# A change to a kernel

A Trainium2 kernel in raw Bass. Each change is traced through the code before it is run; then its result is given, and at the end why.

## The inputs

From the reference program:

~~~python
D_MODEL = 2048
BATCH = 1
SEQ = 512
DEPTH = 2
GRID_W = 64
CTX_LEN = 256
HEAD_DIM = 128
HALF_DIM = HEAD_DIM // 2
AXIS_FREQS = HEAD_DIM // 4
ROPE_THETA = 10000.0
N_HEADS_A = 8
N_KV_A = 2
N_HEADS_B = 8
N_KV_B = 2
G_A = N_HEADS_A // N_KV_A
G_B = N_HEADS_B // N_KV_B
Q_BLOCK = 128
WINDOW = 128
BAND = Q_BLOCK + 2 * WINDOW
ATTN_SCALE = HEAD_DIM ** -0.5
NEG_INF = -1e30
Q_W = (N_HEADS_A + N_HEADS_B) * HEAD_DIM
KV_A_W = N_KV_A * HEAD_DIM
KV_B_W = N_KV_B * HEAD_DIM
KV_W = 2 * KV_A_W + 2 * KV_B_W
ATTN_WIDTH = Q_W
EVEN_IN = Q_W + KV_W + ATTN_WIDTH
POOL_WIDTH = D_MODEL
POOL_SIZES = (2, 4, 8, 16)
N_POOL_GROUPS = len(POOL_SIZES)
POOL_GROUP = POOL_WIDTH // N_POOL_GROUPS
ODD_IN = 2 * POOL_WIDTH
EPS = 1e-6
N_EVEN = (DEPTH + 1) // 2
N_ODD = DEPTH // 2
DEPTH_2 = 1
SB_HEADS = D_MODEL // (2 * HEAD_DIM)
RET_HEADS = D_MODEL // (2 * HEAD_DIM)
SB_WIDTH = SB_HEADS * HEAD_DIM
RET_WIDTH = RET_HEADS * HEAD_DIM
MIX_WIDTH = SB_WIDTH + RET_WIDTH
RET_CHUNK = 128
def setup_inputs(seed=0):
    out = dict(first_inputs(seed))
    for name, value in second_inputs(seed + 1).items():
        if name != "x":
            out[name + "_2"] = value
    return out
def setup_inputs(seed=0):
    import zlib
    import numpy as np
    out = dict(_drawn_inputs(seed))
    spreads = {}
    factors = {'ev_pre_g': 2.772,
     'ev_post_g': 3.002,
     'ev_q_norm': 8.0,
     'ev_k_norm': 8.0,
     'ev_sink': 8.0,
     'od_post_g': 3.659,
     'norm_gain_2': 4.48,
     'sb_q_gain_2': 8.0,
     'sb_k_gain_2': 8.0,
     'ret_norm_gain_2': 8.0}
    for name, (base, spread) in spreads.items():
        noise = np.random.default_rng([zlib.crc32(name.encode()), seed]).standard_normal(out[name].shape)
        drawn = base * np.exp(spread * noise) if base else spread * noise
        out[name] = __import__('jax').numpy.asarray(drawn.astype(out[name].dtype))
    for name, factor in factors.items():
        out[name] = (out[name] * factor).astype(out[name].dtype)
    return out
~~~

## The kernel

This version passes the check below. Parts that the changes do not touch are left out, as marked.

~~~python
from contextlib import ExitStack
import concourse.bass as bass
from concourse import mybir
F32 = mybir.dt.float32
F32R = mybir.dt.float32r
ALU = mybir.AluOpType
ACT = mybir.ActivationFunctionType
AX_X = mybir.AxisListType.X
P = 128
D = 2048
KT = 16
SEQ = 512
CTX = 256
EPS = 1e-6
# ... lines 15 to 31 left out
    def up(self, *keys, by=1):
        self.n += by
        for k in keys:
            self.value[k] = self.n
        return self.sem, by
class Count:
    def then_inc(self, sem, by):
        return self
# ... lines 40 to 46 left out
    def wait_ge(self, sig, key):
        if self.real:
            v = sig.value[key]
            if v > self.past.get(sig.sem.name, 0):
                self.o.wait_ge(sig.sem, v)
                self.past[sig.sem.name] = v
# ... lines 53 to 55 left out
def build(nc, ctx, T, out):
# ... lines 57 to 61 left out
    def place(name, shape, dt, at=None):
# ... lines 63 to 71 left out
    HLO, _ = place("HLO", [P, KT, SEQ], F32R)
    Y, y0 = place("Y", [P, KT, SEQ], F32)
    CT, _ = place("CT", [P, KT, CTX], F32, y0)
    CLO, _ = place("CLO", [P, KT, CTX], F32R, y0)
    CHI, _ = place("CHI", [P, KT, CTX], F32R, y0 + 4 * KT * CTX)
    XN = [place(f"XN{i}", [P, D], F32, h0 + 4 * i * D)[0] for i in range(6)]
    LATE = [place(f"LATE{i}", [P, 4, 256], F32, h0 + 4 * SEQ * (KT + 8 + 2 * i))[0] for i in range(4)]
    NR, NS = 3, 3
# ... lines 80 to 85 left out
    SQ2 = [place(f"SQ{i}", [P, SEQ], F32)[0] for i in range(2)]
    TM, _ = place("TM", [P, SEQ], F32)
    TY, _ = place("TY", [P, SEQ], F32)
    TT_, _ = place("TT", [P, SEQ], F32)
    DUMP, _ = place("DUMP", [P, D], F32, d0)
    RB, _ = place("RB", [P, 6, P], F32, d0 - 2048)
    IDN, _ = place("IDN", [P, P], F32)
    ONE, _ = place("ONE", [P, P], F32)
    CS, _ = place("CS", [P, SEQ], F32)
    SN, _ = place("SN", [P, SEQ], F32)
    MK, _ = place("MK", [P, 3, P], F32)
    COL, _ = place("COL", [P, 304], F32)
    MOD, _ = place("MOD", [P, 3, 48], F32)
    MODX, _ = place("MODX", [P, 32], F32)
    SC, _ = place("SC", [P, 48], F32)
    SM, _ = place("SM", [P, 64], F32)
    s0 = top[0]
    room = end - 32 - s0
    def scratch(name, shape, dt, off):
        size = 4
        for s in shape[1:]:
            size *= s
        assert off + size <= room, (name, off, size, room)
        return place(name, shape, dt, s0 + off)[0]
    K1 = 1024
# ... lines 111 to 114 left out
    PT = scratch("PT", [P, 6, SEQ], F32, 30 * K1)
    QR = scratch("QR", [P, 2, SEQ], F32, 42 * K1)
    MORE = [scratch(f"MORE{i}", [P, 4, 256], F32, 32 * K1 + i * 4 * K1) for i in range(2)]
# ... lines 118 to 124 stand in the diff
    PLO = scratch("PLO", [P, 4, SEQ], F32R, 26112 + 8192)
    RC = scratch("RC", [P, SEQ], F32, 26112 + 16384)
    Q2 = [scratch(f"Q2{i}", [P, 2, SEQ], F32, i * 4 * K1) for i in range(2)]
# ... lines 128 to 134 left out
    WB = [scratch(f"WB{i}", [P, SEQ], F32, 38 * K1 + i * 2 * K1) for i in range(2)]
    TA = [scratch(f"TA{i}", [P, SEQ], F32, 42 * K1 + i * 2 * K1) for i in range(2)]
    TRIR = scratch("TRIR", [P, P], F32R, 46 * K1)
# ... lines 138 to 143 stand in the diff
    G = [[bank("G0"), bank("G1")], [bank("G2"), bank("G3")]]
    S = bank("S", 1024)
    TB = bank("TB")
    OB = bank("OB")
# ... lines 148 to 151 left out
    par, sel, cst, rope, tri, spill, rcd, dkd = map(sig, ("par", "sel", "cst", "rope", "tri", "spill", "rc", "dk"))
    xnd = [sig(f"xn{i}") for i in range(6)]
    back = [sig(f"back{i}") for i in range(4)]
    outd = [sig(f"out{i}") for i in range(4)]
    sigs = raw + mraw + [par, sel, cst, rope, tri, spill, rcd, dkd] + xnd + back + outd
    def on_chip(*names):
        made = [sig(n) for n in names]
        sigs.extend(made)
        return made
    p_col, p_xt, p_stat, p_row, p_cols, p_gemm, p_red, p_score, p_turn, p_pv = on_chip(
        "p_col", "p_xt", "p_stat", "p_row", "p_cols", "p_gemm", "p_red", "p_score", "p_turn", "p_pv")
    p_z, p_cum, p_sv, p_out = on_chip("p_z", "p_cum", "p_sv", "p_out")
    a_intro, a_whi, a_xt, a_sq, a_rs, a_row, a_h, a_ev, a_exp, a_turn, a_silu, a_sqy = on_chip(
        "a_intro", "a_whi", "a_xt", "a_sq", "a_rs", "a_row", "a_h", "a_ev", "a_exp", "a_turn", "a_silu", "a_sqy")
    a_ph, a_st, a_out, a_sum = on_chip("a_ph", "a_st", "a_out", "a_sum")
# ... lines 167 to 174 stand in the diff
    def f(t):
        return t.bitcast(F32)
    def weight(w, n0, nk=KT, k0=0):
        return [w[(k0 + c) * P:(k0 + c + 4) * P, n0:n0 + 256].rearrange("(t p) n -> p t n", p=P)
                for c in range(0, nk, 4)]
    def out_units(w):
        a, b = weight(w, 0), weight(w, 256)
        return [a[:3] + b[:3] + a[3:] + b[3:]] + [weight(w, 256 * i) for i in range(2, 8)]
# ... lines 183 to 202 stand in the diff
    chunks = [c for u in units for c in u]
    first_chunk = [0]
    for u in units:
# ... lines 206 to 216 left out
        last_in[slot] = i
    mod_jobs = ([("ev", T["ev_mod_w"][0], nb, 0, 0, 160) for nb in range(16, 24)]
                + [("od", T["od_mod_w"][0], nb, 1, 0, 208) for nb in range(24)]
# ... lines 220 to 226 stand in the diff
        return h >= 8
    def kv_of(h):
        return h // 4 if h < 8 else 2 + (h - 8) // 4
    def score_jobs(h, qt):
# ... lines 231 to 234 left out
        lo = 512 - n * P
# ... lines 236 to 238 left out
    def make_plan():
        todo = []
        background = []
        gates = [[], []]
        at = {"load": 0, "split": 0, "use": 0, "unit": 0, "pair": 0}
# ... lines 244 to 246 left out
        def put(*stage):
            todo.append(stage)
# ... lines 249 to 252 left out
        def split_next():
            put("split", at["split"])
            at["split"] += 1
            load_next()
        def step(gens):
            for g in list(gens):
                if next(g, False) is False and g in background:
                    background.remove(g)
        def finish(g):
            if g in background:
                for _ in g:
                    pass
                background.remove(g)
# ... lines 266 to 272 stand in the diff
            at["pair"] += n // 8 + 1
            for c in range(n):
                i = at["use"]
                at["use"] += 1
                while at["split"] <= i:
                    split_next()
# ... lines 279 to 287 stand in the diff
                for nt in range(2):
# ... lines 289 to 295 stand in the diff
            def work(u, i, c, last):
                uu, k0 = TWO[c]
                pair = (first + uu) % 2
                if c == 3:
                    gated(pair)
                if c == 6:
# ... lines 302 to 308 stand in the diff
            def work(u, i, c, last):
                for t in range(tiles):
# ... lines 311 to 339 left out
        mods = mod_stream()
# ... lines 341 to 406 left out
        for nt in range(2):
# ... lines 408 to 410 left out
        task = chain([norm_rope(("k", 0), True), norm_rope(("kc", 0), True),
                      norm_rope(("k", 1), True), norm_rope(("kc", 1), True)])
        background.append(task)
        u, pair = gemm("hc", 1)
        finish(task)
        for nt in range(2):
            put("k_copy", 1, nt, pair, u)
        task = chain([norm_rope(("k", 2), False), norm_rope(("k", 3), False)])
        background.append(task)
        pair = at["pair"] % 2
# ... lines 421 to 472 left out
        task = None
        for p in range(8):
# ... lines 475 to 481 left out
            task = pair_task(p)
            background.append(task)
        h_unit = u
        def project_out(layer, h_unit):
# ... lines 486 to 492 left out
            for k in range(12):
                put("y_split", layer, k, h_unit)
            u, first = gemm_two(layer, tail)
# ... lines 496 to 524 stand in the diff
                yield
        need_mods(7)
# ... lines 527 to 533 stand in the diff
            yield
            yield
# ... lines 536 to 547 left out
        def pool_product(g):
            mix_last[g] = at["unit"] + 1
            for uu in range(2):
                u, pair = gemm("p", g)
                for nt in range(2):
                    gated(0)
                    gated(1)
# ... lines 555 to 567 stand in the diff
            for uu in range(2):
                u, pair = gemm("h", 2)
                silu(2, 4 * g + 2 * uu, pair, u)
        h_unit = u
        finish(task)
        pool_product(3)
        need_mods(8 + 23)
# ... lines 575 to 581 stand in the diff
            while events:
                for stage in events.pop(t, []):
# ... lines 584 to 612 left out
        def ret_task(n):
# ... lines 614 to 632 left out
                events.setdefault(t + 15, []).append(("rt_norm", h))
            for _ in timed(events):
# ... lines 635 to 644 stand in the diff
            for i in range(2):
                put("v3_copy", n, i, pair, u)
            if task is not None:
                finish(task)
            task = sb_task(n) if n < 4 else ret_task(n)
# ... lines 650 to 652 left out
        h_unit = u
        need_mods(8 + 24 + 23)
        project_out(3, h_unit)
        for _ in write_out(3):
# ... lines 657 to 661 left out
        what, n = key
# ... lines 663 to 679 left out
    def operand(kind, layer, k):
        if kind == "p":
            return PHI[:, k, :], PLO[:, k, :], (v_pool, (layer, "lo", 3))
        if kind == "y":
            return HHI[:, k, :], HLO[:, k, :], (v_ysp, (layer, k))
        return HHI[:, k, :], HLO[:, k, :], ((v_h, ("x", k)) if layer == 1 else (v_tile, (layer, k)))
# ... lines 686 to 688 left out
        lo, hi, cur, sh = 1, 544, 1, 1
        for _ in range(level):
# ... lines 691 to 721 left out
    def pool_program(e):
        def add(o, a, b):
            return e.o.tensor_tensor(o, a, b, ADD)
        def scratch_free(layer):
            if layer == 1:
                e.wait_ge(p_pv, 15)
            elif layer == 2:
                e.wait_ge(p_gemm, ("mix", 3))
                e.wait_ge(v_pool, (3, "lo", 3))
            else:
                e.wait_ge(p_sv, (15, "end"))
                e.wait_ge(v_gate, (3, 15))
# ... lines 734 to 737 left out
        for stage, *a in plan:
            if stage == "x_spill":
                q, i = a
                e.wait_ge(p_row, i)
                if q == 0:
                    e.wait_ge(a_xt, (5, 3))
                    e.wait_ge(v_xt, (5, 2))
                e.o.dma_start(XS.ap()[:, 4 * q:4 * q + 4, :], XR[:, 4 * q:4 * q + 4, :]).then_inc(
                    *spill.up((1, q), *([1] if q == 3 else []), by=16))
            elif stage == "x_back":
                layer, q = a
                scratch_free(layer)
# ... lines 750 to 765 stand in the diff
                    e.wait_ge(v_ux, (layer, k, 1))
# ... lines 767 to 786 stand in the diff
            elif stage == "pool_level":
                g, level = a
                cur, nxt, lo, hi, sh = level_of(g, level)
                if level:
                    e.wait_ge(g_pool, (g, level - 1))
                else:
                    e.wait_ge(v_pool, (g, "pairs"))
# ... lines 794 to 822 left out
    def act_program(e):
        sq = [None, None]
        chain = None
        ls = [None, None]
        cum = None
        def af(o, i, fn, bias=0.0, scale=1.0):
            return e.o.activation(o, i, fn, bias=bias, scale=scale)
        def cp(o, i, scale=1.0):
            return e.o.activation(o, i, ACT.Copy, scale=scale)
        def rstd(key, stat, n, bank, count):
            e.wait_ge(p_stat, stat)
            e.wait_ge(v_intro, "eps")
            if chain:
                e.wait_ge(*chain)
            af(TY[:, 0:n], bank, ACT.Ln, SM[:, 50:51], 1.0 / count).then_inc(*a_rs.up((key, 1)))
            e.wait_ge(a_rs, (key, 1))
            af(TY[:, 0:n], TY[:, 0:n], ACT.Exp, 0.0, -0.5).then_inc(*a_rs.up((key, 2)))
# ... lines 840 to 852 left out
        for stage, *a in plan:
# ... lines 854 to 975 left out
            elif stage == "silu_b":
                layer, k, pair, nt, u = a
                e.wait_ge(v_silu, (layer, k, "log"))
                af(SQ2[0][:, :], SQ2[0][:, :], ACT.Exp).then_inc(*a_silu.up((layer, k, 4)))
            elif stage == "y_split":
                layer, k, hu = a
                e.wait_ge(v_gate, (layer, k))
                e.wait_ge(p_gemm, (hu, 1))
                cp(HHI[:, k, :], Y[:, k, :]).then_inc(*a_h.up(("y", layer, k)))
            elif stage == "o_copy":
# ... lines 986 to 1018 stand in the diff
                    e.wait_ge(v_tile, (layer, k, "scaled"))
                    e.wait_ge(p_gemm, (hu, 1))
# ... lines 1021 to 1030 stand in the diff
                cp(UP[0][:, j, 16:528], G[pair][nt][:, :]).then_inc(*a_ev.up(("u", g, j)))
            elif stage == "pool_split":
                g, j = a
                e.wait_ge(v_pool, (g, "mean"))
                if g:
                    e.wait_ge(p_gemm, ("mix", g - 1))
                cp(PHI[:, j, :], UP[pooled_in(g)][:, j, 16:528]).then_inc(*a_ph.up((g, j)))
            elif stage == "tables3":
                e.wait_ge(tri, "sb")
                cp(TRIR[:, :], MK[:, 0, :]).then_inc(*a_intro.up("tri"))
# ... lines 1041 to 1048 stand in the diff
                    *a_ev.up((what + "3", 2 * n + nt)))
            elif stage == "v3_copy":
                n, i, pair, u = a
                e.wait_ge(p_gemm, (u, 1))
                if n >= 2:
                    e.wait_ge(p_sv, (2 * n - 3, "end"))
                cp(V2[n % 2][:, 2 * i:2 * i + 2, :], G[pair][i][:, :].rearrange("p (t n) -> p t n", t=2)).then_inc(
                    *a_ev.up(("v3", n, i)))
            elif stage == "turn3":
                (what, h), half = a
                chain = v_nr, ((what + "3", h), "end" if half else "cross")
# ... lines 1060 to 1112 left out
    def dve_program(e):
        sq = [None, None]
        turned = None
        def tt(o, a, b, op):
            return e.o.tensor_tensor(o, a, b, op)
        def ts(o, a, s1, s2, op0, op1=None):
            return e.o.tensor_scalar(o, a, s1, s2, op0, op1) if op1 else e.o.tensor_scalar(o, a, s1, None, op0)
        def stt(o, a, s, b, op0, op1):
            return e.o.scalar_tensor_tensor(out=o, in0=a, scalar=s, in1=b, op0=op0, op1=op1)
        def rstd(key, n, bank, count):
            t, y = TT_[:, 0:n], TY[:, 0:n]
            e.wait_ge(a_rs, (key, 1))
            ts(TM[:, 0:n], bank, 1.0 / count, EPS, MUL, ADD).then_inc(*v_rs.up((key, 1)))
            e.wait_ge(a_rs, (key, 2))
            tt(t, y, y, MUL).then_inc(*v_rs.up((key, 2)))
            e.wait_ge(v_rs, (key, 2))
            stt(t, t, -0.5, TM[:, 0:n], MUL, MUL).then_inc(*v_rs.up((key, 3)))
            e.wait_ge(v_rs, (key, 3))
            stt(y, t, 1.5, y, ADD, MUL).then_inc(*v_rs.up((key, 4)))
# ... lines 1132 to 1145 left out
        for stage, *a in plan:
# ... lines 1147 to 1154 left out
            elif stage == "x_rstd":
                m, y, t, r = RS[:, 12:18], RS[:, 6:12], RS[:, 18:24], RS[:, 24:30]
                e.wait_ge(a_sum, 5)
                ts(m, RS[:, 0:6], 1.0 / D, EPS, MUL, ADD).then_inc(*v_rs.up(("in", 1)))
                e.wait_ge(a_rs, ("in", 2))
                tt(t, y, y, MUL).then_inc(*v_rs.up(("in", 2)))
                e.wait_ge(v_rs, ("in", 2))
                stt(t, t, -0.5, m, MUL, MUL).then_inc(*v_rs.up(("in", 3)))
# ... lines 1163 to 1168 stand in the diff
                e.wait_ge(p_xt, "cast")
                e.o.tensor_copy(TY[:, :], TB[:, :]).then_inc(*v_xt.up("cast"))
            elif stage == "row_cols":
# ... lines 1172 to 1335 left out
            elif stage == "y_split":
                layer, k, hu = a
                e.wait_ge(a_h, ("y", layer, k))
                tt(HLO[:, k, :], Y[:, k, :], f(HHI[:, k, :]), SUB).then_inc(*v_ysp.up((layer, k)))
            elif stage == "o_copy":
                layer, k, pair, nt, u, done = a
                if layer == 3:
                    e.wait_ge(p_gemm, done)
                    e.wait_ge(v_mod, 55)
                    e.wait_ge(v_ysp, (3, 15))
# ... lines 1346 to 1384 stand in the diff
                    e.wait_ge(a_h, ("t", layer, j))
                    stt(HLO[:, j, :], SQ2[j % 2][:, :], MOD[:, layer - 1, j:j + 1], f(HHI[:, j, :]), ADD,
                        SUB).then_inc(*v_tile.up((layer, j)))
                    sq[j % 2] = v_tile, (layer, j)
            elif stage == "pool_first":
                g, = a
                e.wait_ge(a_ev, ("u", g, 3))
# ... lines 1392 to 1499 left out
            elif stage == "x_out":
                q, i = a
                if i % 2:
# ... lines 1503 to 1507 left out
                    e.o.tensor_copy(XO[i][:, :], OB[:, :]).then_inc(*v_out.up((q, i)))
    def pe_program(e):
        tb, ob = (v_intro, "sink"), None
        gf = [[None, None], [None, None]]
        sf = [None, None]
        def mm(o, l, r, start, stop):
# ... lines 1514 to 1519 stand in the diff
            return mm(o, wl, hi, False, stop)
        e.wait_ge(cst, "cst")
# ... lines 1522 to 1526 left out
        for stage, *a in plan:
# ... lines 1528 to 1604 left out
            elif stage == "mm":
# ... lines 1606 to 1609 left out
                for j in (2 * jj, 2 * jj + 1):
# ... lines 1611 to 1616 left out
                    if kind == "hc":
                        e.wait_ge(v_h, ("c", k))
                        if k == 0 and nt == 0:
                            e.wait_ge(*ob)
                        t = split_mm(OB[:, nt * CTX:(nt + 1) * CTX], wh[:, j, cols], wl[:, j, cols], CHI[:, k, :],
                                     CLO[:, k, :], k == 0 and nt == 0, last and j == 3)
                    if j == 3 and (nt or last):
                        named = ([i] if nt else []) + ([(u, nt)] if last else [])
                        if kind == "p" and nt and u == mix_last[layer]:
# ... lines 1626 to 1638 stand in the diff
                    t = split_mm(G[pair][nt][:, :], wh[:, j, cols], wl[:, j, cols], hi, lo, k == 0, k == 15)
                    if k == 15 or nt and j == 3:
                        t.then_inc(*p_gemm.up(*([i] if nt and j == 3 else []),
                                              *([(u, "two", uu, nt)] if k == 15 else [])))
            elif stage == "mt":
# ... lines 1644 to 1648 left out
                for j in range(4):
                    k = 4 * c + j
                    if t_ < 4:
                        cols = slice(t_ * P, t_ * P + P)
                        hi, lo = HHI[:, k, cols], HLO[:, k, cols]
                        ready, key = operand("h", layer, k)[2]
                    else:
                        cols = slice((t_ - 4) * P, (t_ - 4) * P + P)
                        hi, lo = CHI[:, k, cols], CLO[:, k, cols]
# ... lines 1658 to 1710 left out
            elif stage == "turn":
# ... lines 1712 to 1719 left out
                if part:
                    ob = a_turn, (h, qt, part)
                else:
                    tb = a_turn, (h, qt, part)
# ... lines 1724 to 1733 left out
            elif stage == "gate":
                ob = v_gate, (1, a[0])
            elif stage == "silu_b":
                layer, k, pair, nt, u = a
                gf[pair][nt] = v_silu, (layer, k)
            elif stage == "o_copy":
# ... lines 1740 to 1775 stand in the diff
                gf[pair][i] = a_ev, ("v3", n, i)
            elif stage in ("st_z", "rt_z"):
                h, kt = a
                c0, b, i = kt * P, h // 2 % 2, h % 2
                e.wait_ge(*sf[kt % 2])
# ... lines 1781 to 1861 left out
    sq = np.stack([np.eye(P), np.ones((P, P))]).astype(f4)
# ... lines 1863 to 1905 left out
~~~

## The check

Each version is built for the chip and then run in the instruction-level simulator with its race detector on. The run must end, and the outputs must be finite and agree with the reference within bounds. A version can fail by a data race, a semaphore race, a deadlock, NaN or inf, wrong values, a read of memory that it has not written, or a refusal by the build. The simulator fills memory that was never written with NaN and refuses most reads of bytes that still belong to an earlier tile. The race detector takes semaphore waits and drains, with what follows from them, as order. Queue order serves between TensorE's matmuls and transposes, except in the row-tile case below; on another engine it does not order a compute instruction's write after an earlier compute instruction's read, whatever the distance. It also counts as data races, when nothing orders them, two engines on one PSUM bank and 32-partition quadrant, reads included; two matmuls from different row tiles of one tiling mode into one bank and quadrant; and two Pool instructions in which different Q7 cores both read or both write the same 16 partitions, the cores being counted from each operand's start partition. A wait on an engine's compute instruction covers its earlier compute instructions. Most reads of SBUF or PSUM bytes last written under another tensor's name are refused, padding included.

## Change 1, to the kernel above

~~~diff
--- before.py
+++ after.py
@@ -118,7 +118,9 @@
     ROW = [scratch(f"ROW{i}", [P, 256], F32, 40 * K1 + i * K1) for i in range(2)]
     RS = scratch("RS", [P, 32], F32, 44 * K1)
     SC32 = scratch("SC32", [P, KT, 32], F32, 42 * K1)
-    SACC = scratch("SACC", [P, SEQ], F32, 44 * K1)
+    YSQ = [scratch(f"YSQ{i}", [P, SEQ], F32, 32 * K1 + i * 2 * K1) for i in range(2)]
+    XY = [scratch(f"XY{i}", [P, SEQ], F32, 36 * K1 + i * 2 * K1) for i in range(2)]
+    SUMS = [scratch(f"SUM{i}", [P, SEQ], F32, 40 * K1 + i * 2 * K1) for i in range(3)]
     XR = scratch("XR", [P, KT, SEQ], F32, 0)
     UP = [scratch(f"UP{i}", [P, 4, 544], F32, i * 8704) for i in range(3)]
     PHI = scratch("PHI", [P, 4, SEQ], F32R, 26112)
@@ -138,6 +140,8 @@
     ONER = scratch("ONER", [P, P], F32R, 46 * K1 + 512)
     XO = [scratch(f"XO{i}", [P, SEQ], F32, 32 * K1 + i * 2 * K1) for i in range(4)]
     LS2 = [LS, LSB]
+    SQ4 = SQ2 + [TM, TT_]
+    ROOT1, ROOT2, NORM2 = COL[:, 12:16], COL[:, 32:36], COL[:, 36:40]
     OFF = {3: 0, 2: 128, 1: 384, 0: 768}
     def bank(name, n=512):
         return ctx.enter_context(nc.psum_tensor(name, [P, n], F32))
@@ -167,8 +171,8 @@
     v_intro, v_wlo, v_xt, v_rs, v_xn, v_cols, v_h, v_acc, v_mod, v_nr, v_sm, v_gate, v_silu = on_chip(
         "v_intro", "v_wlo", "v_xt", "v_rs", "v_xn", "v_cols", "v_h", "v_acc", "v_mod", "v_nr", "v_sm", "v_gate",
         "v_silu")
-    v_ysp, v_ux, v_tile, v_pool, v_res, v_st, v_out = on_chip(
-        "v_ysp", "v_ux", "v_tile", "v_pool", "v_res", "v_st", "v_out")
+    v_ysp, v_ux, v_tile, v_pool, v_res, v_st, v_out, v_xy = on_chip(
+        "v_ysp", "v_ux", "v_tile", "v_pool", "v_res", "v_st", "v_out", "v_xy")
     g_sum, g_ux, g_pad, g_pool = on_chip("g_sum", "g_ux", "g_pad", "g_pool")
     XS = nc.dram_tensor("x_spill", [P, KT, SEQ], F32)
     MUL, ADD, SUB, MAX, MIN = ALU.mult, ALU.add, ALU.subtract, ALU.max, ALU.min
@@ -183,20 +187,26 @@
     def pool_units(g):
         return [weight(T["od_pool_w"][0, g], 0, 4), weight(T["od_pool_w"][0, g], 256, 4)]
     ev_w, od_w, w2 = T["ev_w_in"][0], T["od_w_in"][0], T["w_in_2"][0]
-    first_k, first_v = weight(ev_w, 2048), weight(ev_w, 2304)
-    units = [[c for kv in zip(first_k, first_v) for c in kv], weight(ev_w, 2560), weight(ev_w, 2816)]
+    def both(w, n0, n1):
+        return [c for two in zip(weight(w, n0), weight(w, n1)) for c in two]
+    units = [both(ev_w, 2048, 2304), weight(ev_w, 2560), weight(ev_w, 2816)]
     for p in range(8):
         units += [weight(ev_w, 3072 + 256 * p), weight(ev_w, 256 * p)]
     units += out_units(T["ev_w_out"][0])
     for g in range(4):
-        units += [weight(od_w, 512 * g), weight(od_w, 512 * g + 256)]
-        if g:
+        if g == 0:
+            units += [both(od_w, 0, 256)]
+        else:
+            units += [weight(od_w, 512 * g), weight(od_w, 512 * g + 256)]
             units += pool_units(g - 1)
         units += [weight(od_w, 2048 + 512 * g), weight(od_w, 2048 + 512 * g + 256)]
     units += pool_units(3)
     units += out_units(T["od_w_out"][0])
     for p in range(4):
-        units += [weight(w2, 1024 * i + 256 * p) for i in range(4)]
+        if p == 0:
+            units += [both(w2, 0, 1024), weight(w2, 2048), weight(w2, 3072)]
+        else:
+            units += [weight(w2, 1024 * i + 256 * p) for i in range(4)]
     for p in range(4):
         units += [weight(w2, 4096 + 1024 * i + 256 * p) for i in range(4)]
     units += out_units(T["w_out_2"][0])
@@ -220,7 +230,7 @@
                 + [("w2", T["w_ada_2"][0], nb, 2, 32, 256) for nb in range(24)])
     TWO = [(0, 0), (0, 4), (0, 8), (1, 0), (1, 4), (1, 8), (0, 12), (1, 12)]
     def added_by_pool(k):
-        return (k % 8 in (0, 2, 4, 6, 7) or k % 4 == 1) and k < 14
+        return k > 1
     def x_done(layer, k):
         return (g_ux, (layer, k)) if added_by_pool(k) else (v_ux, (layer, k, 2))
     def banded(h):
@@ -266,7 +276,7 @@
         def gated(pair):
             while gates[pair]:
                 finish(gates[pair].pop())
-        def unit(work):
+        def unit(work, quiet=False):
             u = at["unit"]
             at["unit"] += 1
             n = len(units[u])
@@ -279,9 +289,10 @@
                 work(u, i, c, c == n - 1)
                 while at["split"] < min(i + NS, len(chunks)):
                     split_next()
-                step([mods])
+                if not (quiet and c >= n - 2):
+                    step([mods])
             return u
-        def gemm(kind, layer):
+        def gemm(kind, layer, quiet=False):
             pair = at["pair"] % 2
             gated(pair)
             def work(u, i, c, last):
@@ -289,7 +300,28 @@
                     for jj in range(2):
                         put("mm", kind, layer, u, i, c, nt, jj, pair, last)
                         step(background)
-            return unit(work), pair
+            return unit(work, quiet), pair
+        def gemm_dual(layer, tiles):
+            first = at["pair"] % 2
+            gated(0)
+            gated(1)
+            u = at["unit"]
+            at["unit"] += 1
+            at["pair"] += 2
+            for c in range(8):
+                i = at["use"]
+                at["use"] += 1
+                while at["split"] <= i:
+                    split_next()
+                for jj in range(2):
+                    for nt in range(2):
+                        put("mm2", "h", layer, u, i, c % 2, c // 2 * 4, nt, jj, (first + c) % 2)
+                    next(tiles, None)
+                while at["split"] < min(i + NS, len(chunks)):
+                    split_next()
+            for _ in tiles:
+                pass
+            return u, first
         def gemm_two(layer, tail):
             first = at["pair"] % 2
             gated(first)
@@ -302,7 +334,7 @@
                     tail()
                 for nt in range(2):
                     for jj in range(2):
-                        put("mm2", layer, u, i, uu, k0, nt, jj, pair)
+                        put("mm2", "y", layer, u, i, uu, k0, nt, jj, pair)
                         step(background)
             return unit(work), first
         def gemm_tok(layer, tiles, pair):
@@ -496,29 +528,47 @@
             for uu in range(2):
                 for nt in range(2):
                     put("o_copy", layer, 2 * uu + nt, (first + uu) % 2, nt, u, (u, "two", uu, nt))
+            more = products(layer, range(4), 3)
             for uu in range(2, 8):
-                if layer == 3 and uu % 2 == 0:
-                    background.append(write_out(uu // 2 - 1))
-                u, pair = gemm("y", layer)
+                if layer == 3:
+                    if uu % 2 == 0:
+                        background.append(write_out(uu // 2 - 1))
+                else:
+                    background.append(more)
+                u, pair = gemm("y", layer, uu == 7 and layer < 3)
+                finish(more)
                 for nt in range(2):
-                    put("o_copy", layer, 2 * uu + nt, pair, nt, u, (u, nt))
-            if layer < 3:
-                put("o_rstd", layer)
+                    k = 2 * uu + nt
+                    put("o_copy", layer, k, pair, nt, u, (u, nt))
+                    if layer < 3 and k >= 14:
+                        put("o_more", layer, k)
+                more = products(layer, (2 * uu, 2 * uu + 1), 3)
             return u
+        def products(layer, tiles, apart):
+            for k in tiles:
+                for _ in range(apart):
+                    yield
+                put("o_more", layer, k)
+                if k == 13:
+                    for _ in range(7):
+                        yield
+                    put("o_sums", layer)
         def next_layer(layer, h_unit):
-            for k in range(0, KT, 2):
-                for k2 in ([0, 1, 2, 3] if k == 0 else [k + 2, k + 3] if k + 2 < KT else []):
-                    put("x_add", layer - 1, k2)
-                put("x_square", layer, k)
-            put("x_keep", layer)
-            put("h_rstd", layer)
-            def rest():
-                for k in range(5, KT + 1):
+            put("o_rstd", layer - 1)
+            put("n_rstd", layer)
+            put("x_add", layer - 1, 0)
+            put("x_add", layer - 1, 1)
+            put("x_add", layer - 1, 2)
+            def tiles():
+                for k in range(KT + 1):
+                    if k + 3 < KT:
+                        put("x_add", layer - 1, k + 3)
+                        if k % 4 == 0:
+                            put("x_keep", layer, k // 4)
                     put("tile", layer, k, h_unit)
-                    yield
-            for k in range(5):
-                put("tile", layer, k, h_unit)
-            background.append(rest())
+                    if k > 3:
+                        yield
+            return gemm_dual(layer, tiles())
         def write_out(q):
             for i in range(4):
                 put("x_out", q, i)
@@ -527,7 +577,7 @@
         put("gate_gain", 1)
         h_unit = project_out(1, h_unit)
         need_mods(8 + 15)
-        next_layer(2, h_unit)
+        first_unit = next_layer(2, h_unit)
         put("pads")
         def pool_group(g):
             put("pool_first", g)
@@ -555,13 +605,17 @@
                     put("mix_gate", g, 2 * uu + nt, pair, nt, u)
         task = None
         for g in range(4):
-            for uu in range(2):
-                u, pair = gemm("h", 2)
-                if task is not None:
+            if g == 0:
+                u, first = first_unit
+                for uu in range(2):
+                    for nt in range(2):
+                        put("u_copy", 0, 2 * uu + nt, (first + uu) % 2, nt, (u, "two", uu, nt))
+            else:
+                for uu in range(2):
+                    u, pair = gemm("h", 2)
                     finish(task)
-                for nt in range(2):
-                    put("u_copy", g, 2 * uu + nt, pair, nt, u)
-            if g:
+                    for nt in range(2):
+                        put("u_copy", g, 2 * uu + nt, pair, nt, (u, nt))
                 pool_product(g - 1)
             task = pool_group(g)
             background.append(task)
@@ -575,7 +629,7 @@
         put("gate_gain", 2)
         h_unit = project_out(2, h_unit)
         need_mods(8 + 24 + 15)
-        next_layer(3, h_unit)
+        first_unit = next_layer(3, h_unit)
         put("tables3")
         def timed(events):
             t = 0
@@ -635,10 +689,15 @@
                 yield
         task = None
         for n in range(8):
-            for what in "qk":
-                u, pair = gemm("h", 3)
-                for nt in range(2):
-                    put("qk_copy", what, n, nt, pair, u)
+            for x, what in enumerate("qk"):
+                if n == 0:
+                    u, first = first_unit
+                    for nt in range(2):
+                        put("qk_copy", what, n, nt, (first + x) % 2, (u, "two", x, nt))
+                else:
+                    u, pair = gemm("h", 3)
+                    for nt in range(2):
+                        put("qk_copy", what, n, nt, pair, (u, nt))
             pair = at["pair"] % 2
             gated(pair)
             u = gemm_tok(3, 4, pair)
@@ -750,16 +809,20 @@
                 e.wait_ge(spill, layer)
                 e.o.dma_start(XR[:, 4 * q:4 * q + 4, :], XS.ap()[:, 4 * q:4 * q + 4, :]).then_inc(
                     *back[q].up(layer, by=16))
-            elif stage == "o_copy":
-                layer, k, pair, nt, u, done = a
-                if layer < 3 and k < 14:
-                    e.wait_ge(a_sqy, (layer, k))
-                    if k == 0:
-                        scratch_free(layer)
-                        e.o.tensor_copy(SACC[:, :], SQ2[0][:, :]).then_inc(*g_sum.up((layer, k)))
-                    else:
-                        e.wait_ge(g_sum, (layer, k - 1))
-                        add(SACC[:, :], SACC[:, :], SQ2[nt][:, :]).then_inc(*g_sum.up((layer, k)))
+            elif stage == "o_more":
+                layer, k = a
+                if 0 < k < 14:
+                    scratch_free(layer)
+                    for x, (name, ready, key) in enumerate((("y", a_sqy, (layer, k)), ("b", v_xy, (layer, k)),
+                                                            ("c", a_sq, ("e", layer, k)))):
+                        tile = (SQ4[k % 4], XY[k % 2], YSQ[k % 2])[x]
+                        e.wait_ge(ready, key)
+                        if k == 1:
+                            old = (SQ4[0], XY[0], YSQ[0])[x]
+                        else:
+                            old = SUMS[x]
+                            e.wait_ge(g_sum, (layer, k - 1, name))
+                        add(SUMS[x][:, :], old[:, :], tile[:, :]).then_inc(*g_sum.up((layer, k, name)))
             elif stage == "x_add":
                 layer, k = a
                 if added_by_pool(k):
@@ -767,20 +830,21 @@
                     e.wait_ge(back[k // 4], layer)
                     add(Y[:, k, :], Y[:, k, :], XR[:, k, :]).then_inc(*g_ux.up((layer, k)))
             elif stage == "x_keep":
-                layer, = a
-                e.wait_ge(g_ux, (layer - 1, 13))
-                e.wait_ge(v_ux, (layer - 1, 15, 2))
-                for q in range(4):
-                    e.wait_ge(back[q], layer - 1)
-                e.o.dma_start(XS.ap(), Y[:, :, :]).then_inc(*spill.up(layer, by=16))
+                layer, q = a
+                e.wait_ge(g_ux, (layer - 1, 4 * q + 3))
+                if q == 0:
+                    e.wait_ge(v_ux, (layer - 1, 1, 2))
+                e.wait_ge(back[q], layer - 1)
+                e.o.dma_start(XS.ap()[:, 4 * q:4 * q + 4, :], Y[:, 4 * q:4 * q + 4, :]).then_inc(
+                    *spill.up((layer, q), *([layer] if q == 3 else []), by=16))
             elif stage == "pads":
-                e.wait_ge(g_ux, (1, 13))
-                e.wait_ge(v_ux, (1, 15, 2))
+                e.wait_ge(g_ux, (1, 15))
+                e.wait_ge(v_ux, (1, 1, 2))
                 for i in range(3):
                     e.o.memset(UP[i][:, :, :], 0.0).then_inc(*g_pad.up(i))
             elif stage == "pool_first":
                 g, = a
-                e.wait_ge(v_ux, (1, 15, 2))
+                e.wait_ge(g_ux, (1, 15))
                 if g:
                     e.wait_ge(v_pool, (g - 1, "rc"))
                 e.o.dma_start(RC[:, :], T["t_rcnt"][g]).then_inc(*rcd.up(g, by=16))
@@ -986,33 +1050,49 @@
                 layer, k, pair, nt, u, done = a
                 if layer < 3:
                     e.wait_ge(p_gemm, done)
-                    e.wait_ge(*sq[nt])
-                    af(SQ2[nt][:, :], G[pair][nt][:, :], ACT.Square).then_inc(*a_sqy.up((layer, k)))
-                    sq[nt] = (g_sum, (layer, k)) if k < 14 else (p_stat, ("o", layer, k))
+                    if k >= 4:
+                        e.wait_ge(g_sum, (layer, max(k - 4, 1), "y"))
+                    elif k < 2:
+                        e.wait_ge(*sq[k])
+                    else:
+                        e.wait_ge(v_ysp, (layer, 15))
+                    af(SQ4[k % 4][:, :], G[pair][nt][:, :], ACT.Square).then_inc(*a_sqy.up((layer, k)))
+                    if k % 4 < 2:
+                        sq[k % 4] = g_sum, (layer, max(k, 1), "y")
                     e.wait_ge(v_ysp, (layer, 15))
                     e.wait_ge(v_intro, ("gate", layer))
                     cp(Y[:, k, :], G[pair][nt][:, :], MOD[:, layer - 1, 32 + k:33 + k]).then_inc(
                         *a_ev.up(("o", layer, k)))
+            elif stage == "o_more":
+                layer, k = a
+                e.wait_ge(a_ev, ("o", layer, k))
+                if k >= 2:
+                    e.wait_ge(g_sum, (layer, max(k - 2, 1), "c"))
+                elif layer == 1:
+                    e.wait_ge(p_pv, 15)
+                else:
+                    e.wait_ge(p_gemm, ("mix", 3))
+                    e.wait_ge(v_pool, (3, "lo", 3))
+                af(YSQ[k % 2][:, :], Y[:, k, :], ACT.Square).then_inc(*a_sq.up(("e", layer, k)))
             elif stage == "o_rstd":
                 layer, = a
-                rstd(("o", layer), ("o", layer, 15), SEQ, OB[:, :], D)
-            elif stage == "x_square":
-                layer, k = a
-                for x in range(2):
-                    t = ((SQ2[0], SQ2[1]), (TM, TT_))[k // 2 % 2][x]
-                    e.wait_ge(*x_done(layer - 1, k + x))
-                    if k >= 4:
-                        e.wait_ge(p_stat, ("n", layer, k - 4))
-                    elif k == 2:
-                        e.wait_ge(v_rs, (("o", layer - 1), 4))
-                    else:
-                        e.wait_ge(*sq[x])
-                    af(t[:, :], Y[:, k + x, :], ACT.Square).then_inc(*a_sq.up(("n", layer, k + x)))
-                sq[:] = [(p_stat, ("n", layer, k))] * 2
-                chain = p_stat, ("n", layer, k)
-            elif stage == "h_rstd":
+                e.wait_ge(p_stat, ("o", layer, 15))
+                af(COL[:, 4:8], OB[:, 0:4], ACT.Ln, SM[:, 50:51], 1.0 / D).then_inc(*a_rs.up((("o", layer), 1)))
+                e.wait_ge(a_rs, (("o", layer), 1))
+                af(COL[:, 4:8], COL[:, 4:8], ACT.Exp, 0.0, -0.5).then_inc(*a_rs.up((("o", layer), 2)))
+                e.wait_ge(p_xt, ("r1", layer))
+                if chain:
+                    e.wait_ge(*chain)
+                cp(TY[:, :], TB[:, :]).then_inc(*a_xt.up(("r1", layer)))
+            elif stage == "n_rstd":
                 layer, = a
-                rstd(("n", layer), ("n", layer, 14), SEQ, OB[:, :], D)
+                e.wait_ge(v_rs, (("n", layer), "sum"))
+                af(COL[:, 24:28], NORM2, ACT.Ln, SM[:, 50:51], 1.0 / D).then_inc(*a_rs.up((("n", layer), 1)))
+                e.wait_ge(a_rs, (("n", layer), 1))
+                af(COL[:, 24:28], COL[:, 24:28], ACT.Exp, 0.0, -0.5).then_inc(*a_rs.up((("n", layer), 2)))
+                e.wait_ge(p_xt, ("r2", layer))
+                cp(TT_[:, :], S[:, 0:512]).then_inc(*a_xt.up(("r2", layer)))
+                chain = v_ux, (layer - 1, 15, 1)
             elif stage == "tile":
                 layer, k, hu = a
                 if k < KT:
@@ -1021,10 +1101,9 @@
                     e.o.activation(HHI[:, k, :], SQ2[k % 2][:, :], ACT.Identity,
                                    bias=MOD[:, layer - 1, k:k + 1]).then_inc(*a_h.up(("t", layer, k)))
                     sq[k % 2] = v_tile, (layer, k)
-                chain = v_tile, (layer, k - 1 if k else 0)
             elif stage == "u_copy":
-                g, j, pair, nt, u = a
-                e.wait_ge(p_gemm, (u, nt))
+                g, j, pair, nt, done = a
+                e.wait_ge(p_gemm, done)
                 e.wait_ge(g_pad, 2)
                 if g:
                     e.wait_ge(v_pool, (g - 1, "lo", 3))
@@ -1041,8 +1120,8 @@
                 e.wait_ge(*x_done(2, 15))
                 cp(ONER[:, :], ONE[:, :]).then_inc(*a_intro.up("one"))
             elif stage == "qk_copy":
-                what, n, nt, pair, u = a
-                e.wait_ge(p_gemm, (u, nt))
+                what, n, nt, pair, done = a
+                e.wait_ge(p_gemm, done)
                 if n >= 2:
                     e.wait_ge(p_sv, (2 * n - 3, "end"))
                 cp((Q2 if what == "q" else K2)[n % 2][:, nt, :], G[pair][nt][:, :]).then_inc(
@@ -1163,6 +1242,8 @@
                 e.wait_ge(v_rs, ("in", 3))
                 stt(r, t, 1.5, y, ADD, MUL).then_inc(*v_rs.up(("in", 4)))
                 e.wait_ge(v_rs, ("in", 4))
+                e.wait_ge(v_intro, "sc")
+                e.o.tensor_copy(NORM2, RS[:, 2:6]).then_inc(*v_rs.up(("in", "kept")))
                 for n in range(6):
                     ts(RB[:, n, :], ONE[:, :], RS[:, 24 + n:25 + n], None, MUL).then_inc(*v_xn.up(n))
             elif stage == "x_cast":
@@ -1346,39 +1427,75 @@
                     e.wait_ge(back[k // 4], 3)
                     stt(Y[:, k, :], G[pair][nt][:, :], MOD[:, 2, 32 + k:33 + k], XR[:, k, :], MUL, ADD).then_inc(
                         *v_res.up(k))
+                elif k % 4 < 2:
+                    sq[k % 4] = g_sum, (layer, max(k, 1), "y")
+            elif stage == "o_more":
+                layer, k = a
+                e.wait_ge(a_ev, ("o", layer, k))
+                e.wait_ge(back[k // 4], layer)
+                if k >= 2:
+                    e.wait_ge(g_sum, (layer, max(k - 2, 1), "b"))
+                elif layer == 1:
+                    e.wait_ge(p_pv, 15)
+                else:
+                    e.wait_ge(p_gemm, ("mix", 3))
+                    e.wait_ge(v_pool, (3, "lo", 3))
+                tt(XY[k % 2][:, :], Y[:, k, :], XR[:, k, :], MUL).then_inc(*v_xy.up((layer, k)))
             elif stage == "o_rstd":
                 layer, = a
-                rstd(("o", layer), SEQ, OB[:, :], D)
+                m, y, t = COL[:, 0:4], COL[:, 4:8], COL[:, 8:12]
+                e.wait_ge(p_stat, ("o", layer, 15))
+                ts(m, OB[:, 0:4], 1.0 / D, EPS, MUL, ADD).then_inc(*v_rs.up((("o", layer), 1)))
+                e.wait_ge(a_rs, (("o", layer), 2))
+                tt(t, y, y, MUL).then_inc(*v_rs.up((("o", layer), 2)))
+                e.wait_ge(v_rs, (("o", layer), 2))
+                stt(t, t, -0.5, m, MUL, MUL).then_inc(*v_rs.up((("o", layer), 3)))
+                e.wait_ge(v_rs, (("o", layer), 3))
+                stt(ROOT1, t, 1.5, y, ADD, MUL).then_inc(*v_rs.up((("o", layer), 4)))
+            elif stage == "n_rstd":
+                layer, = a
+                m, y, t = COL[:, 20:24], COL[:, 24:28], COL[:, 28:32]
+                e.wait_ge(p_stat, ("m", layer))
+                e.wait_ge(v_rs, (("o", layer - 1), 4))
+                tt(t, OB[:, 8:12], ROOT1, MUL).then_inc(*v_rs.up((("n", layer), "yy")))
+                e.wait_ge(v_rs, (("n", layer), "yy"))
+                stt(t, OB[:, 4:8], 2.0, t, MUL, ADD).then_inc(*v_rs.up((("n", layer), "xy")))
+                e.wait_ge(v_rs, (("n", layer), "xy"))
+                tt(t, t, ROOT1, MUL).then_inc(*v_rs.up((("n", layer), "added")))
+                e.wait_ge(v_rs, (("n", layer), "added"))
+                tt(NORM2, NORM2, t, ADD).then_inc(*v_rs.up((("n", layer), "total")))
+                e.wait_ge(v_rs, (("n", layer), "total"))
+                ts(NORM2, NORM2, 0.0, None, MAX).then_inc(*v_rs.up((("n", layer), "sum")))
+                e.wait_ge(v_rs, (("n", layer), "sum"))
+                ts(m, NORM2, 1.0 / D, EPS, MUL, ADD).then_inc(*v_rs.up((("n", layer), 1)))
+                e.wait_ge(a_rs, (("n", layer), 2))
+                tt(t, y, y, MUL).then_inc(*v_rs.up((("n", layer), 2)))
+                e.wait_ge(v_rs, (("n", layer), 2))
+                stt(t, t, -0.5, m, MUL, MUL).then_inc(*v_rs.up((("n", layer), 3)))
+                e.wait_ge(v_rs, (("n", layer), 3))
+                stt(ROOT2, t, 1.5, y, ADD, MUL).then_inc(*v_rs.up((("n", layer), 4)))
+                e.wait_ge(v_mod, (23, 47)[layer - 2])
+                g = MOD[:, layer - 1, 16:32]
+                gain = COL[:, 80:96] if layer == 2 else COL[:, 112:128]
+                stt(g, g, 1.0, gain, ADD, MUL).then_inc(*v_intro.up(("gain", layer)))
             elif stage == "x_add":
                 layer, k = a
-                e.wait_ge(v_rs, (("o", layer), 4))
-                e.wait_ge(a_ev, ("o", layer, k))
+                e.wait_ge(a_xt, ("r1", layer))
+                e.wait_ge(a_sq, ("e", layer, k))
+                e.wait_ge(v_xy, (layer, k))
                 tt(Y[:, k, :], Y[:, k, :], TY[:, :], MUL).then_inc(*v_ux.up((layer, k, 1)))
                 if not added_by_pool(k):
                     e.wait_ge(v_ux, (layer, k, 1))
                     e.wait_ge(back[k // 4], layer)
                     tt(Y[:, k, :], Y[:, k, :], XR[:, k, :], ADD).then_inc(*v_ux.up((layer, k, 2)))
-            elif stage == "x_square":
-                layer, k = a
-                if k:
-                    t, t2 = ((SQ2[0], SQ2[1]), (TM, TT_))[k // 2 % 2]
-                    e.wait_ge(a_sq, ("n", layer, k + 1))
-                    tt(t[:, :], t[:, :], t2[:, :], ADD).then_inc(*v_ux.up(("n", layer, k)))
-                sq[:] = [(p_stat, ("n", layer, k))] * 2
-            elif stage == "h_rstd":
-                layer, = a
-                rstd(("n", layer), SEQ, OB[:, :], D)
-                e.wait_ge(v_mod, (23, 47)[layer - 2])
-                g = MOD[:, layer - 1, 16:32]
-                gain = COL[:, 80:96] if layer == 2 else COL[:, 112:128]
-                stt(g, g, 1.0, gain, ADD, MUL).then_inc(*v_intro.up(("gain", layer)))
             elif stage == "tile":
                 layer, k, hu = a
                 if k < KT:
-                    e.wait_ge(v_rs, (("n", layer), 4))
+                    e.wait_ge(a_xt, ("r2", layer))
                     e.wait_ge(v_intro, ("gain", layer))
                     e.wait_ge(*sq[k % 2])
-                    stt(SQ2[k % 2][:, :], Y[:, k, :], MOD[:, layer - 1, 16 + k:17 + k], TY[:, :], MUL,
+                    e.wait_ge(*x_done(layer - 1, k))
+                    stt(SQ2[k % 2][:, :], Y[:, k, :], MOD[:, layer - 1, 16 + k:17 + k], TT_[:, :], MUL,
                         MUL).then_inc(*v_tile.up((layer, k, "scaled")))
                 if k > 0:
                     j = k - 1
@@ -1514,6 +1631,10 @@
             return e.o.matmul(o, l, r, start=start, stop=stop, skip_group_check=True)
         def tr(o, i):
             return e.o.transpose(o, i, IDN[:, :])
+        def token_sums(x, tile, start):
+            for n in range(4):
+                t = mm(OB[:, 4 * x + n:4 * x + n + 1], tile[:, n * P:(n + 1) * P], ONE[:, 0:1], start and n == 0, True)
+            return t
         def split_mm(o, wh, wl, hi, lo, start, stop):
             mm(o, wh, hi, start, False)
             mm(o, wh, lo, False, False)
@@ -1626,13 +1747,13 @@
                             named.append(("mix", layer))
                         t.then_inc(*p_gemm.up(*named))
             elif stage == "mm2":
-                layer, u, i, uu, k0, nt, jj, pair = a
+                kind, layer, u, i, uu, k0, nt, jj, pair = a
                 wh, wl = WHI[i % NS], WLO[i % NS]
                 cols = slice(nt * P, nt * P + P)
                 e.wait_ge(v_wlo, i)
                 for j in (2 * jj, 2 * jj + 1):
                     k = k0 + j
-                    hi, lo, (ready, key) = operand("y", layer, k)
+                    hi, lo, (ready, key) = operand(kind, layer, k)
                     e.wait_ge(ready, key)
                     if k == 0:
                         e.wait_ge(*gf[pair][nt])
@@ -1740,36 +1861,46 @@
                 layer, k, pair, nt, u, done = a
                 gf[pair][nt] = (a_ev, ("o", layer, k)) if layer < 3 else (v_res, k)
                 if layer < 3 and k >= 14:
-                    if k == 14:
-                        e.wait_ge(g_sum, (layer, 13))
-                        e.wait_ge(*ob)
-                        mm(OB[:, :], ONE[:, :], SACC[:, :], True, False)
                     e.wait_ge(a_sqy, (layer, k))
-                    mm(OB[:, :], ONE[:, :], SQ2[nt][:, :], False, k == 15).then_inc(*p_stat.up(("o", layer, k)))
+                    token_sums(0, SQ4[k % 4], False).then_inc(*p_stat.up(("o", layer, k)))
+            elif stage == "o_sums":
+                layer, = a
+                e.wait_ge(*ob)
+                for x, name in enumerate("ybc"):
+                    e.wait_ge(g_sum, (layer, 13, name))
+                    token_sums(x, SUMS[x], x == 0)
+            elif stage == "o_more":
+                layer, k = a
+                if k >= 14:
+                    e.wait_ge(v_xy, (layer, k))
+                    token_sums(1, XY[k % 2], False)
+                    e.wait_ge(a_sq, ("e", layer, k))
+                    token_sums(2, YSQ[k % 2], False).then_inc(*p_stat.up(*([("m", layer + 1)] if k == 15 else [])))
             elif stage == "o_rstd":
-                ob = v_rs, (("o", a[0]), 1)
-            elif stage == "x_square":
-                layer, k = a
-                t, t2 = ((SQ2[0], SQ2[1]), (TM, TT_))[k // 2 % 2]
-                if k == 0:
-                    e.wait_ge(a_sq, ("n", layer, 0))
-                    e.wait_ge(*ob)
-                    mm(OB[:, :], ONE[:, :], t[:, :], True, False)
-                    e.wait_ge(a_sq, ("n", layer, 1))
-                    mm(OB[:, :], ONE[:, :], t2[:, :], False, False).then_inc(*p_stat.up(("n", layer, k)))
-                else:
-                    e.wait_ge(v_ux, ("n", layer, k))
-                    mm(OB[:, :], ONE[:, :], t[:, :], False, k == 14).then_inc(*p_stat.up(("n", layer, k)))
-            elif stage == "h_rstd":
-                ob = v_rs, (("n", a[0]), 1)
+                layer, = a
+                e.wait_ge(v_rs, (("o", layer), 4))
+                e.wait_ge(*tb)
+                for n in range(4):
+                    t = tr(TB[:, n * P:(n + 1) * P], ROOT1[:, n:n + 1].to_broadcast([P, P]))
+                t.then_inc(*p_xt.up(("r1", layer)))
+                tb = a_xt, ("r1", layer)
+            elif stage == "n_rstd":
+                layer, = a
+                e.wait_ge(v_rs, (("n", layer), 4))
+                e.wait_ge(*sf[0])
+                for n in range(4):
+                    t = tr(S[:, n * P:(n + 1) * P], ROOT2[:, n:n + 1].to_broadcast([P, P]))
+                t.then_inc(*p_xt.up(("r2", layer)))
+                sf[0] = a_xt, ("r2", layer)
+                ob = v_rs, (("n", layer), "xy")
             elif stage == "u_copy":
-                g, j, pair, nt, u = a
+                g, j, pair, nt, done = a
                 gf[pair][nt] = a_ev, ("u", g, j)
             elif stage == "mix_gate":
                 g, j, pair, nt, u = a
                 gf[pair][nt] = v_gate, (2, 4 * g + j)
             elif stage == "qk_copy":
-                what, n, nt, pair, u = a
+                what, n, nt, pair, done = a
                 gf[pair][nt] = a_ev, (what + "3", 2 * n + nt)
             elif stage == "v3_copy":
                 n, i, pair, u = a
~~~

### Trace

1. Hunks in order.
 - Scratch: SACC (44K) gives way to YSQ (32K–36K), XY (36K–40K) and SUMS (40K–46K).
 - SQ4 = SQ2 + TM, TT_. ROOT1, ROOT2 and NORM2 are columns 12:16, 32:36 and 36:40 of COL.
 - Semaphore v_xy is new.
 - `units`: `both(...)` merges the first two units of layers 2 and 3 into units of 8 chunks.
 - `added_by_pool` becomes k > 1.
 - Plan: `quiet`, `gemm_dual`, kind in "mm2", `products`, "o_more", "o_sums", "n_rstd"; x_keep by quarter; "x_square" and "h_rstd" removed; u_copy and qk_copy carry a done key.
 - Pool: three running sums on g_sum, x_keep quarters on spill, new waits in pads and pool_first.
 - ACT: squares into SQ4 and YSQ; o_rstd reads OB[:, 0:4]; TY is copied from TB and TT_ from S.
 - DVE: NORM2 kept in x_rstd; XY products; o_rstd and n_rstd read OB.
 - PE: `token_sums` into OB columns 0:12, transposes into TB and S.

2. Scratch ranges. SUM2 starts at 40960 + 4096 = 45056 and ends at 47104, exactly where TRIR (46 * 1024 = 47104) starts. XR ends at 32768, where YSQ0 starts. In layer 1 the range held PT and QR; Pool enters after `e.wait_ge(p_pv, 15)`, as do ACT and DVE at k < 2. In layer 2 PHI ends at 34304, PLO at 42496 and RC at 44544; the waits are `("mix", 3)` and `(3, "lo", 3)`, and both cover the last PE and DVE reads. The left-out stages that read PT cannot be examined. No overlap is open in the printed lines.

3. NORM2 and COL. Who writes COL[:, 36:40] first? In the printed lines, `e.o.tensor_copy(NORM2, RS[:, 2:6])`, after a wait on "sc". RS[:, 0:6] holds raw sums of squares, since `ts(m, RS[:, 0:6], 1.0 / D, EPS, ...)` divides them. COL's loader is left out. The update `(yy*r + 2*xy)*r` is the growth of |x + r*y|^2, and each DVE step waits on the previous one, so the arithmetic closes.

4. Units against the plan. Layer 2, g = 0: one 8-chunk unit, then two silu units, matching `[both(od_w, 0, 256)]` and the 2048 pair. Layer 3, p = 0: q/k dual, then 2048 and 3072. `c % 2` chooses the accumulator pair and `c // 2 * 4` the first k, as `zip` interleaves them. The last mm2 of a chunk is jj = 1, nt = 1, which signals i. Both k = 15 ends signal `(u, "two", uu, nt)`, and u_copy and qk_copy wait on those.

5. Could gemm_dual deadlock with the three weight slots? Call m of the tile generator reaches stage m + 3. After c = 0 (m = 2) stage 5 is out, so the lo tiles 0..3 of chunk 0 exist in the queues before the split of c = 3, which waits for c = 0. c = 2 needs stage 8 and m = 6 gives 9. c = 4 needs stage 12 and m = 10 gives 13. c = 6 needs stage 16 and m = 13 reaches it. No cycle.

6. Product stages. In the uu = 7 gemm the background gets 16 steps: o_more 12 at step 4, o_more 13 at step 7, o_sums at step 14. Then o_copy 14, o_more 14, o_copy 15, o_more 15. ACT's o_copy 4 waits g_sum for max(0, 1) = 1, put during uu = 2; o_copy 14 waits for 10, put during uu = 6. o_more 15 waits for sum 13, already put. The slots SQ4[k % 4], XY[k % 2] and YSQ[k % 2] are released by those sums. No cycle here.

7. has_written bits in OB. o_sums starts once, at x = 0, n = 0, clearing the bank's bits. The Trainium skill, "PSUM — Partial Sum Buffer", says that a matmul without the first flag overwrites where the bit is clear and adds where it is set. So columns 1..11 are overwritten, and tiles 14 and 15 add. Every output covers 128 partitions. The values close. Whether left-out mod stages touch OB between o_more 15 and n_rstd cannot be seen.

8. Spill by quarter. k = 0, 4, 8, 12 adds tiles 3, 7, 11, 15 just before keeping quarters 0..3. `e.wait_ge(spill, layer)` asks for the total after q = 3, which needs all four DMAs. `back[q]` guards the XS quarter being overwritten. Closed. The pads wait on g_ux 15 and v_ux (1, 1, 2), the latter later on DVE than all reads of XR.

9. Readers of OB in o_rstd. ACT: `e.wait_ge(p_stat, ("o", layer, 15))`, then `af(COL[:, 4:8], OB[:, 0:4], ACT.Ln, ...)`, signalling a_rs key 1. DVE: `e.wait_ge(p_stat, ("o", layer, 15))`, then `ts(m, OB[:, 0:4], 1.0 / D, EPS, MUL, ADD)`. Does anything order the two reads? DVE's only wait on this ACT chain, `e.wait_ge(a_rs, (("o", layer), 2))`, comes after its read. ACT's read waits for nothing from DVE's. The helper `rstd` on DVE begins with `e.wait_ge(a_rs, (key, 1))` before it reads the bank; the new body has no such wait. Earlier waits of DVE (a_ev of o 15) and of ACT (g_sum) lie before both reads. The two reads touch one bank on all four quadrants, unordered.

10. PE's writes near those reads. p_stat ("o", layer, 15) is signalled inside PE's o_copy 15. PE then runs o_more 15: `token_sums(1, XY[k % 2], False)` after v_xy 15 and `token_sums(2, YSQ[k % 2], False)` after a_sq 15, both writing OB[:, 4:12]. DVE's o_rstd comes after its own o_more 15, so its `ts` can run while PE writes columns 4:8. ACT's Ln likewise follows its own square 15, which releases PE's last four matmuls. Neither reader waits for `("m", layer + 1)`. The Trainium skill, in the same PSUM page, says that two engines on one bank and quadrant collide whatever the columns, reads against reads included.

11. The other new PSUM readers. DVE's n_rstd waits p_stat ("m", layer) before OB[:, 8:12], and ACT's n_rstd reads only COL and S. The TB and S transposes are released by p_xt and returned through a_xt. Each DVE instruction has one PSUM input. These close.

12. Weighing. The unordered accesses to OB at o_rstd of layer 1 come on every schedule: ACT read beside DVE read, and both beside PE's last token sums. The kernel would otherwise run on to plausible values, since the columns are disjoint. No earlier failure appears in the printed lines. The forecast is a PSUM bank conflict on OB, reported as a data race.

Verdict before the run: it fails with a data race (chance of passing: 8 in 100).

### Result

The version failed with a data race.

~~~text
PsumBankConflict: PSUM bank conflict (core 0): DVE READ(OB) and the earlier PE WRITE(OB) both use PSUM bank 7, partitions 0-31, and nothing orders them: the earlier instruction is PE instruction #4314 and engine DVE is only synchronized with PE instructions through #4306.
Prior Instruction I-16077 :  PE Matmult out=[dt.float32@OB_set+11:[[512, 128], [1, 1]]] in=[dt.float32@ONE_86_set:[[128, 128], [1, 1]], dt.float32@YSQ1_109_set+384:[[512, 128], [1, 128]]] start_tensor_calc=False stop_tensor_calc=True tile_size=(128, 128) tile_position=(0, 0)  update:S[s_p_stat]++1
Current Instruction I-7728 : DVE TensorScalarPtr wait:S[s_p_stat]>=15 out=[dt.float32@COL_90_set:[[304, 128], [1, 4]]] in=[dt.float32@OB_set:[[512, 128], [1, 4]], 0.00048828125, 0.000001] op0=AluOpType.mult reverse0=False op1=AluOpType.add reverse1=False apply_transpose=False is_tensor_scalar_addr=False is_scalar_tensor_tensor=False is_tensor_tensor_scan=False negate_second_output=False  update:S[s_v_rs]++1
~~~

## Trying a fix

Steps 9 and 10 found this fault. DVE instruction I-7728 waits only for s_p_stat 15, the `("o", layer, 15)` signal, so it knows PE only through #4306. PE #4314 is the last `token_sums(2, YSQ[k % 2], False)`, writing `OB_set+11`. ACT's Ln needs the same later signal, and the two reads need an order.

~~~diff
--- before.py
+++ after.py
@@ -1077,5 +1077,5 @@
             elif stage == "o_rstd":
                 layer, = a
-                e.wait_ge(p_stat, ("o", layer, 15))
+                e.wait_ge(p_stat, ("m", layer + 1))
                 af(COL[:, 4:8], OB[:, 0:4], ACT.Ln, SM[:, 50:51], 1.0 / D).then_inc(*a_rs.up((("o", layer), 1)))
                 e.wait_ge(a_rs, (("o", layer), 1))
@@ -1445,5 +1445,6 @@
                 layer, = a
                 m, y, t = COL[:, 0:4], COL[:, 4:8], COL[:, 8:12]
-                e.wait_ge(p_stat, ("o", layer, 15))
+                e.wait_ge(p_stat, ("m", layer + 1))
+                e.wait_ge(a_rs, (("o", layer), 1))
                 ts(m, OB[:, 0:4], 1.0 / D, EPS, MUL, ADD).then_inc(*v_rs.up((("o", layer), 1)))
                 e.wait_ge(a_rs, (("o", layer), 2))
~~~

Both readers now follow PE's last sums, and DVE reads only after ACT's Ln. PE's signal needs just `v_xy` and `a_sq` of tile 15, which both engines issue before o_rstd, so no cycle forms. The later DVE reads in n_rstd follow the same waits. What remains is a fault that the first one hid, most likely in left-out mod stages that may use OB, or in the reused scratch and COL columns. Chance of passing: 71 in 100.

The patched version passed the check.

The pass confirms that `("m", layer + 1)` and a_rs key 1 order both readers of OB in the simulator; the patched version was not run on a chip. The patch cures the fault. It gives up reading the first sums beside PE's last eight matmuls. DVE's direct wait adds no order, since key 1 implies it. The order of the two reads could also be made in ACT, by a wait for v_rs key 1. Neither hunk was tested alone.

## Why change 1 failed

The rule is the PSUM page's: two engines may not use one bank and 32-partition quadrant at once, whatever the columns, two reads included. Before the change, p_stat `("o", layer, 15)` marked PE's last sum into OB ahead of `o_rstd`, and DVE's helper `rstd` waited for a_rs key 1 before its read.

A chip could be harmed: the page reports PSUM_COLLISION and mostly wrong data for colliding readers when the accesses overlap. That overlap was not run here.

The trace in hindsight. The forecast was right. Step 10 decided it, and the message names its pair, PE's write and DVE's read. Step 9's pair, the reads by ACT's Ln and DVE's `ts`, is a second fault by the same rule. The message does not name it, and the patched version orders it too.

Step 11 is false in "ACT's n_rstd reads only COL and S": its Ln also takes `SM[:, 50:51]`, in SBUF, so nothing changes. Step 12's "plausible values" is a guess. Step 2's PT and QR readers and step 7's mod stages rest on left-out lines. The patched version keeps the scratch layout and all three sums in OB, so its pass bears out steps 2 and 7 as far as the check reaches.

To carry over. When several accumulations are packed into one PSUM bank, check that each engine's read of any column is ordered against every TensorE write to the same bank and quadrants, not just against the writes to its own columns: the read waits for the write, or the write waits for the read. Check two reading engines against each other in the same way.
